# A change to a kernel

A Trainium2 kernel in raw Bass for eight cores. Each change is traced through the code before it is run; then its result is given, and at the end why.

## The inputs

From the reference program:

~~~python
D_MODEL = 1024
BATCH = 1
SEQ = 512
DEPTH = 1
DEC_BATCH = 1
DEC_SEQ = 32
PAST_LEN = 512
CHUNK = 64
EPS = 1e-6
GLA_HEADS = 4
GLA_DK = 128
GLA_DV = 256
GLA_RANK = 16
GLA_TAU = 16.0
SWA_HEADS = 16
SWA_KV_HEADS = 2
SWA_HD = 64
SWA_GROUP = SWA_HEADS // SWA_KV_HEADS
WINDOW = 128
WIN_CHUNKS = WINDOW // CHUNK
D_FF = 2816
GLA_QK_W = GLA_HEADS * GLA_DK
GLA_V_W = GLA_HEADS * GLA_DV
SWA_Q_W = SWA_HEADS * SWA_HD
SWA_KV_W = SWA_KV_HEADS * SWA_HD
SPLITS = (GLA_QK_W, GLA_QK_W, GLA_V_W, GLA_V_W, GLA_RANK,
          SWA_Q_W, SWA_KV_W, SWA_KV_W, D_MODEL, D_MODEL)
IN_W = sum(SPLITS)
kernel_name = "hybrid_gla_swa_macaron_stream_step"
_drawn_inputs = setup_inputs
def setup_inputs(seed: int = 0) -> dict:
    key = jax.random.key(seed)
    ks = jax.random.split(key, 24)
    f32 = jnp.float32
    def nrm(k, shape, scale):
        return jax.random.normal(k, shape, f32) * scale
    L = DEPTH
    return {
        "x_prompt": nrm(ks[0], (BATCH, SEQ, D_MODEL), 1.0),
        "x_sample": nrm(ks[1], (DEC_BATCH, DEC_SEQ, D_MODEL), 1.0),
        "state_gla": nrm(ks[2], (L, DEC_BATCH, GLA_HEADS, GLA_DK, GLA_DV), 1.0),
        "cache_swa_k": nrm(ks[3], (L, DEC_BATCH, WINDOW, SWA_KV_HEADS, SWA_HD), 1.0),
        "cache_swa_v": nrm(ks[4], (L, DEC_BATCH, WINDOW, SWA_KV_HEADS, SWA_HD), 1.0),
        "norm_ffn1": 1.0 + nrm(ks[5], (L, D_MODEL), 0.02),
        "w_ffn1_in": nrm(ks[6], (L, D_MODEL, 2 * D_FF), D_MODEL ** -0.5),
        "w_ffn1_out": nrm(ks[7], (L, D_FF, D_MODEL), D_FF ** -0.5),
        "norm_mix": 1.0 + nrm(ks[8], (L, D_MODEL), 0.02),
        "w_in": nrm(ks[9], (L, D_MODEL, IN_W), D_MODEL ** -0.5),
        "w_gla_gate_up": nrm(ks[10], (L, GLA_RANK, GLA_QK_W), GLA_RANK ** -0.5),
        "b_gla_gate": nrm(ks[11], (L, GLA_QK_W), 0.1),
        "gla_norm": 1.0 + nrm(ks[12], (L, GLA_DV), 0.02),
        "swa_sinks": nrm(ks[13], (L, SWA_HEADS), 0.5),
        "w_branch_gla": nrm(ks[14], (L, GLA_V_W, D_MODEL), GLA_V_W ** -0.5),
        "w_branch_swa": nrm(ks[15], (L, SWA_Q_W, D_MODEL), SWA_Q_W ** -0.5),
        "w_out": nrm(ks[16], (L, D_MODEL, D_MODEL), D_MODEL ** -0.5),
        "norm_ffn2": 1.0 + nrm(ks[17], (L, D_MODEL), 0.02),
        "w_ffn2_in": nrm(ks[18], (L, D_MODEL, 2 * D_FF), D_MODEL ** -0.5),
        "w_ffn2_out": nrm(ks[19], (L, D_FF, D_MODEL), D_FF ** -0.5),
        "norm_final": 1.0 + nrm(ks[20], (D_MODEL,), 0.02),
    }
def setup_inputs(seed=0):
    import zlib
    import numpy as np
    out = dict(_drawn_inputs(seed))
    spreads = {}
    factors = {'norm_ffn1': 4.602,
     'gla_norm': 53.244,
     'swa_sinks': 200.0,
     'norm_ffn2': 20.745,
     'norm_final': 25.809,
     'w_branch_swa': 20.127}
    for name, (base, spread) in spreads.items():
        noise = np.random.default_rng([zlib.crc32(name.encode()), seed]).standard_normal(out[name].shape)
        drawn = base * np.exp(spread * noise) if base else spread * noise
        out[name] = __import__('jax').numpy.asarray(drawn.astype(out[name].dtype))
    for name, factor in factors.items():
        out[name] = (out[name] * factor).astype(out[name].dtype)
    return out
~~~

## The kernel

This version passes the check below. Parts that the changes do not touch are left out, as marked.

~~~python
from contextlib import ExitStack
import concourse.bass as bass
from concourse import mybir
import numpy as np
ALU = mybir.AluOpType
ACT = mybir.ActivationFunctionType
F32 = mybir.dt.float32
F32R = mybir.dt.float32r
AX_X = mybir.AxisListType.X
NCORES = 8
P = 128
D = 1024
KD = D // P
NP, NS = 512, 32
T = NP
OWN = NP // NCORES
PRE = T - OWN
NO = OWN + NS
DFF = 2816
KF = DFF // P
EPS = 1e-6
GH, GDK, GDV, GRANK = 4, 128, 256, 16
GTAU = 16.0
SH, SKV, SHD, WIN = 16, 2, 64, 128
SG = SH // SKV
KEYS_O, KEYS_S = WIN + OWN, WIN + NS
# ... lines 27 to 30 left out
NT = T // P
# ... lines 32 to 37 left out
K_WIN = K_LM + NLV * (NO // 2)
# ... lines 39 to 45 left out
STEPS_O, STEPS_S = SG // 2, 2
NSTEP = STEPS_O + STEPS_S
NG = G_SINK + 2 * NSTEP
FO_SPLIT = ((0, 8), (8, 7), (15, 7))
UC = KD * P
BC = 512
KT_UNIT = UC // BC
NB = D // BC
HB = BC // 2
# ... lines 55 to 91 left out
def program_order():
    steps, unit, block = [], 0, 0
    def add(kind, name, n_units=0):
# ... lines 95 to 114 left out
    for kind, name in MIX_ORDER:
# ... lines 116 to 137 left out
STEPS, N_UNITS = program_order()
# ... lines 139 to 159 left out
    bank, before, last, count = [], [], {}, [0, 0]
# ... lines 161 to 168 left out
BANK, BEFORE = bank_order()
# ... lines 170 to 191 left out
RAW_SLOT = slots({0: RAW, **dict(zip(U_GROW, RAW_GROWN))})
PART_SLOT = slots({0: WPARTS, U_LATE: WPARTS_LATE}, NATIVE)
# ... lines 194 to 207 left out
def build(nc, a, outs):
    (x_in, w_f1i, w_f1o, w_mix, w_f2, table, vectors, state_in, cache_kT, cache_vT, cache_v, rows_gla,
         rows_fin) = a
    o_y, o_state, o_kp, o_vp, o_ks, o_vs = outs
    with ExitStack() as ctx:
        def sem(name):
            return ctx.enter_context(nc.semaphore(name))
# ... lines 215 to 217 left out
            def place(self, name, shape, dt=F32):
                size = (int(np.prod(shape[1:])) * 4 + 31) // 32 * 32
                assert self.at + size <= self.end, (name, self.at + size - self.end)
                t = nc.alloc_sbuf_tensor_at(name, shape, dt, offset=self.at)
                self.at += size
                return t
# ... lines 224 to 240 left out
        xt = whole.place("xt", [NO, D])
        state = whole.place("state", [P, GH, GDV])
        gup = whole.place("gup", [3 * 2 * GRANK, GH * GDK], F32R)
        small = whole.place("small", [P, 88])
# ... lines 245 to 247 left out
        X, XSIZE = whole.at, KD * T * 4
# ... lines 249 to 264 left out
        gv = r.place("gv", [P, 2, NT, GDV])
# ... lines 266 to 269 left out
        kdT = r.place("kdT", [P, GH, NT, P])
# ... lines 271 to 273 left out
        LATE2 = r.at
        kst_o = r.place("kst_o", [P, SKV, KEYS_O])
        kst_s = r.place("kst_s", [P, SKV, KEYS_S])
        vkeys = r.place("vkeys", [P, 3, P])
# ... lines 278 to 285 stand in the diff
        bo = r.place("bo", [P, GH, NO])
        osum = r.place("osum", [P, KD, NO])
        OSHL = r.at
        osHL = r.place("osHL", [P, KD, 2, NO], F32R)
        gA = r.place("gA", [NO, D])
        gB = r.place("gB", [NO, D])
# ... lines 292 to 294 left out
        ob = instead(OB, "ob", [NO, GH, GDV])
# ... lines 296 to 318 left out
        fin_row = r.place("fin_row", [NO, D])
        r = Region(SQS, 2 * T * 4)
        gla_row = r.place("gla_row", [NO, GDV])
        junk = r.place("junk", [NO, BC])
        qtok = junk
        hidt = Region(FP, 2 * T * 4).place("hidt", [NO, 2, HB])
        hid2 = Region(HID2, HID + HIDSIZE - HID2).place("hid2", [P, KF, 2, NO], F32R)
        ident, ones = tab[:, K_ID:K_ID + P], tab[:, K_ONE:K_ONE + P]
        eps, one = tab[:, K_EPS:K_EPS + 1], tab[:, K_1:K_1 + 1]
        win_mask = tab[:, K_WIN:K_WIN + KEYS_O]
# ... lines 329 to 337 stand in the diff
        s_const = sem("s_const")
        s_vec = sem("s_vec")
        s_x = [sem(f"s_x{i}") for i in range(KD // 2)]
        s_raw = [sem(f"s_raw{i}") for i in range(RAW + sum(RAW_GROWN))]
# ... lines 342 to 344 left out
        s_unit = sem("s_unit")
# ... lines 346 to 350 left out
        s_fin_row = sem("s_fin_row")
        s_h = sem("s_h")
        s_high = sem("s_high")
        s_state = sem("s_state")
        s_warm = sem("s_warm")
        s_sq = sem("s_sq")
        s_nrm = sem("s_nrm")
# ... lines 358 to 363 stand in the diff
        s_tanh = sem("s_tanh")
        s_hid = sem("s_hid")
        s_hO = sem("s_hO")
        s_mixin = sem("s_mixin")
# ... lines 368 to 376 left out
        s_gx = sem("s_gx")
        s_A = sem("s_A")
        s_srs = sem("s_srs")
# ... lines 380 to 391 stand in the diff
        def arrived(u):
            s, _, turn = RAW_SLOT[u]
            return s_raw[s], 16 * turn
        def parts(u):
            return wH[PART_SLOT[u][0]], wL[PART_SLOT[u][0]]
        def emptied(kind, name, blocks=1):
            return s_free, BLOCK_OF[kind, name] + blocks
        attention = [(kind, name) for kind, name, units, _ in STEPS if not units and kind not in NO_BLOCK]
        def filled(kind, name):
            if (kind, name) in UNITS_OF:
                return s_unit, UNITS_OF[kind, name][-1] + 1
            return s_att, attention.index((kind, name)) + 1
# ... lines 404 to 411 left out
        def gate_raw(u):
            r = raw[RAW_SLOT[u][0]][:, 0:KD * GRANK].rearrange("p (k r) -> p k r", k=KD)
            return r.unsqueeze(2).broadcast_to([P, KD, 3, GRANK])
        def gate_up_raw(u):
            return raw[RAW_SLOT[u][0]][0:3 * 2 * GRANK, KD * GRANK:KD * GRANK + GH * GDK]
        def halves(x, f, late):
            return x.rearrange("p h (a t f) -> p h a t f", t=2, f=f)[:, :, :, late, :]
        def level_tokens(f):
# ... lines 420 to 428 stand in the diff
            def load(u):
                s, prev, _ = RAW_SLOT[u]
                n = unit_cols(u)
# ... lines 432 to 441 left out
                if prev in NATIVE:
                    sp.wait_ge(s_unit, prev + 1)
                elif prev is not None:
                    sp.wait_ge(*parted(prev))
                elif s >= RAW:
                    grown = [i for i in range(len(RAW_GROWN)) if s >= RAW + sum(RAW_GROWN[:i])][-1]
                    sp.wait_ge(*emptied(*FREED_BY[grown], 2 if FREED_BY[grown][0] in TWO_BLOCKS else 1))
                sp.dma_start(raw[s][:, 0:n], src).then_inc(s_raw[s], 16)
            sp.dma_start(vec[:, :], vectors).then_inc(s_vec, 16)
            load(0)
            load(1)
            for i in range(2, KD // 2):
# ... lines 454 to 462 stand in the diff
            for u in range(N_UNITS):
                if u == U_MIX:
                    gate = gate_columns(parts(u)[0], u)
                    pool.wait_ge(s_wH, SPLIT_RANK[u])
                    pool.tensor_tensor(gate[:, :, :, 1], gate_raw(u), gate[:, :, :, 0].bitcast(F32), ALU.subtract
                                       ).then_inc(s_gate_low, 1)
                    pool.wait_ge(s_gate_low, 1)
                    pool.tensor_tensor(gup[:, :], gate_up_raw(u), gup[:, :].bitcast(F32), ALU.subtract
                                       ).then_inc(s_low_pool, 1)
                elif low_on_pool(u) and u not in NATIVE:
                    n = unit_cols(u)
                    high, low = parts(u)
                    pool.wait_ge(s_wH, SPLIT_RANK[u])
                    pool.tensor_tensor(low[:, 0:n], raw[RAW_SLOT[u][0]][:, 0:n], high[:, 0:n].bitcast(F32),
                                       ALU.subtract).then_inc(s_low_pool, 1)
        @block.tensor
        def _(pe):
            def mm(out, lhsT, rhs, start=True, stop=True):
                return pe.matmul(out, lhsT, rhs, start=start, stop=stop, skip_group_check=True)
# ... lines 482 to 485 left out
            def three(out, u, c, xH, xL, start, stop):
                high, low = (w[:, c * P:(c + 1) * P] for w in parts(u))
# ... lines 488 to 490 left out
            def full_block(b, units, xH, xL, split=((0, KD),), ready=None):
                out = bank_free(b)
                last = split[-1][0] + split[-1][1]
                for u, (k0, n) in zip(units, split):
                    pe.wait_ge(*parted(u))
                    for k in range(k0, k0 + n):
                        if ready is not None:
                            pe.wait_ge(ready[0], ready[1] + k + 1)
                        m = three(out[:, :], u, k - k0, xH[:, k], xL[:, k], k == 0, k == last - 1)
                    m.then_inc(s_unit, 1)
            def window_block(b, u):
                out = bank_free(b)
                pe.wait_ge(*parted(u))
                for k in range(KD):
                    m = three(out[:, S0:T], u, k, hH[:, k, S0:T], hL[:, k, S0:T], k == 0, k == KD - 1)
                m.then_inc(s_unit, 1)
            def own_part(b, u, part, last, xHL, k0, ready):
                out = bank_free(b) if part == 0 else banks[BANK[b]]
                high, low = parts(u)
                pe.wait_ge(*parted(u))
                if ready is not None:
                    pe.wait_ge(*ready)
                for i in range(KT_UNIT):
                    k, cols = k0 + i, slice(i * BC, (i + 1) * BC)
                    mm(out[0:NO, :], xHL[:, k, 0], high[:, cols], start=(part == 0 and i == 0), stop=False)
# ... lines 516 to 521 stand in the diff
                if ready is not None:
                    pe.wait_ge(*ready)
                for i in range(KT_UNIT):
                    m = mm(out[0:NO, :], x[:, k0 + i], raw[RAW_SLOT[u][0]][:, i * BC:(i + 1) * BC], start=False,
                           stop=(last and i == KT_UNIT - 1))
                m.then_inc(s_unit, 1)
            def features(b, x, tiles):
                out = bank_free(b)
                for i, c in enumerate(tiles):
                    m = pe.transpose(out[:, i * NO:(i + 1) * NO], x[:, c * P:(c + 1) * P], ident[0:NO, 0:NO])
                m.then_inc(s_att, 1)
            def norm(n):
                pe.wait_ge(s_acc, (KD - 1) * (n + 1))
                if n:
                    pe.wait_ge(s_rstd, n)
                mm(norm_bank[:, :], ones, sqsum[:, :]).then_inc(s_nrm, 1)
            def first_blocks():
# ... lines 539 to 541 left out
                def low_of_x(k):
                    pe.wait_ge(s_h, k + 1)
                    for u in range(2):
                        m = mm(banks[u][:, :], parts(u)[0][:, k * P:(k + 1) * P], hL[:, k], start=False,
                               stop=(k == KD - 1))
                        if k == KD - 1:
                            m.then_inc(s_unit, 1)
                def low_of_w(u, k):
                    if k == 0:
                        pe.wait_ge(*parted(u))
# ... lines 552 to 569 left out
            for kind, name, units, b in STEPS:
# ... lines 571 to 582 left out
                elif kind == "GLR":
                    out = bank_free(b)
                    u, rows = units[0], 3 * 2 * GRANK
                    pe.wait_ge(*parted(u))
# ... lines 587 to 591 left out
                    m.then_inc(s_unit, 1)
# ... lines 593 to 597 left out
                elif kind in PARTED:
                    part, last = name[1], name[1] == PARTS[kind] - 1
                    half = min(part * NB // (KD // KT_UNIT), NB - 1)
                    k0 = part * KT_UNIT
                    x, x32, ready = {
                        "BS": (osHL, osum, (s_os, 1)),
                        "BG": (ogHL, og32, emptied("OG", half)),
                        "WO": (mHL, m32, emptied("MT", half)),
                        "F2I": (hO, osum, (s_xt, half + 1)),
                        "F2O": (hid2, None, emptied("HT", part)),
                    }.get(kind, (hO, hO32, (s_hO, 1)))
                    if kind in ("BG", "WO"):
                        k0 = part // 2 * KT_UNIT
                    if units[0] in NATIVE:
# ... lines 612 to 617 stand in the diff
                    pe.wait_ge(s_xf, 1)
                    out = bank_free(b)
                    for i in range(BC // P):
                        m = pe.transpose(out[0:NO, i * P:(i + 1) * P], xf[:, name * (BC // P) + i], ident)
                    m.then_inc(s_att, 1)
                elif kind == "QT":
                    pe.wait_ge(*emptied("SQ", name))
                    features(b, qtok, range(BC // P))
                elif kind == "GT":
                    pe.wait_ge(*emptied("GQ", 0))
# ... lines 628 to 634 left out
                elif kind == "XT":
                    pe.wait_ge(*emptied("WO", name))
                    features(b, xt, range(4 * name, 4 * name + 4))
                elif kind == "HT":
                    pe.wait_ge(*emptied("F2I", name))
                    features(b, hidt[:, name % 2], range(HB // P))
                elif kind == "VK":
                    pe.wait_ge(*emptied("SV", 0))
# ... lines 643 to 646 left out
                elif kind == "LG":
                    pe.wait_ge(*emptied("GLR", 0))
                    mm(bank_free(b)[:, :], gup[:, name * P:(name + 1) * P], glr[:, :]).then_inc(s_att, 1)
# ... lines 650 to 656 left out
                elif kind == "VT":
                    pe.wait_ge(*emptied("GV", name))
                    out = bank_free(b)
                    for t in range(NT):
                        n = min(P, PRE - t * P)
                        pe.transpose(out[0:n, t * P:(t + 1) * P], vtmp[:, name % 2, t * P:t * P + n], ident)
                    out = bank_free(b + 1)
                    pe.transpose(out[0:NO, 0:P], vtmp[:, name % 2, T:T + NO], ident).then_inc(s_att, 1)
                elif kind == "PS":
                    pe.wait_ge(*emptied("PT", name))
# ... lines 667 to 673 stand in the diff
                    keys, _ = attention_shape(name)
                    if name < STEPS_O:
                        q, k = qo[:, 2 * name:2 * name + 2, :], kst_o
                        pe.wait_ge(*emptied("QT", name // 2))
                    else:
                        q, k = qs[:, 4 * (name - STEPS_O):4 * (name - STEPS_O) + 4, :], kst_s
                        pe.wait_ge(*emptied("QT", name - STEPS_O))
                    pe.wait_ge(s_kst, 1)
                    mm(bank_free(b)[:, 0:SKV * keys], q.rearrange("p j t -> p (j t)"),
                       k[:, :, :].rearrange("p g k -> p (g k)")).then_inc(s_att, 1)
                elif kind == "PR":
                    keys, rest = attention_shape(name)
                    pe.wait_ge(s_pr, name + 1)
                    out = bank_free(b)
                    for g in range(SKV):
                        for i, n in enumerate((WIN, rest)):
                            m = pe.transpose(out[0:n, (2 * g + i) * P:(2 * g + i + 1) * P],
# ... lines 691 to 704 stand in the diff
                    pe.transpose(bank_free(b)[:, 0:P], otok[:, :], ident).then_inc(s_att, 1)
                elif kind == "DG":
                    pe.wait_ge(s_gx, 1)
                    out = bank_free(b)
                    for h in range(GH):
                        m = mm(out[0:NO, h * NO:(h + 1) * NO], kg[:, h], qg[:, h])
# ... lines 711 to 723 left out
                elif kind == "OX":
                    pe.wait_ge(s_A, name + 1)
                    pe.wait_ge(*emptied("KT", 0))
                    pe.wait_ge(*emptied("VT", 2 * name + 1, 2))
                    pe.wait_ge(*emptied("PS", name))
# ... lines 729 to 733 left out
                    mm(out[:, 0:GDV], kdTo[0:NO, name], v).then_inc(s_att, 1)
        @block.scalar
        def _(act):
            links = 0
            def link(ins):
                nonlocal links
                links += 1
                ins.then_inc(s_act, 1)
                act.wait_ge(s_act, links)
            def split(u):
                if u in NATIVE:
                    return
                s, prev, _ = PART_SLOT[u]
                n = unit_cols(u)
                act.wait_ge(*arrived(u))
                if prev is not None:
                    act.wait_ge(s_unit, prev + 1)
                elif s >= WPARTS:
                    act.wait_ge(s_unit, U_LAST_FULL + 1)
                if u == U_MIX:
                    act.activation(gate_columns(wH[s], u)[:, :, :, 0], gate_raw(u), ACT.Copy)
                    rows = slice(2 * 2 * GRANK, 3 * 2 * GRANK)
                    act.wait_ge(s_gate_zero, 1)
                    act.activation(gup[rows, :], gate_up_raw(u)[rows], ACT.Copy).then_inc(s_wH, 1)
                    return
                act.activation(wH[s][:, 0:n], raw[RAW_SLOT[u][0]][:, 0:n], ACT.Copy).then_inc(s_wH, 1)
            def square(n, k):
# ... lines 761 to 770 stand in the diff
                act.activation(rstd[:, :], rstd[:, :], ACT.Exp, scale=-0.5).then_inc(s_rstd, 1)
            for i in range(2):
                act.dma_start(xT[:, 2 * i:2 * i + 2, :], x_in[:, 2 * i:2 * i + 2, :]).then_inc(s_x[i], 16)
            act.preload_act_table_set("natural_log_exp_and_others")
            split(0)
            act.wait_ge(s_vec, 16)
            for k in range(KD):
                act.wait_ge(s_x[k // 2], 16)
                act.activation(hH[:, k], xT[:, k], ACT.Copy, scale=vec[:, G_FFN1 + k:G_FFN1 + k + 1]
# ... lines 780 to 788 left out
            for kind, name, units, b in STEPS:
                for u in units:
                    for v in SPLITS_AT[u]:
                        split(v)
                if kind == "F1I" and name[1] == 0:
                    act.wait_ge(*emptied(kind, name))
                    act.activation(ft[:, :], fg[:, :], ACT.Tanh, scale=0.5).then_inc(s_tanh, 1)
                elif kind == "F1O":
                    if name == 0:
                        act.preload_act_table_set("natural_log_exp_and_others")
# ... lines 799 to 804 stand in the diff
                                   ).then_inc(s_xsq, 1)
                    act.wait_ge(s_xsq, (0 if kind == "WO" else NB) + name[0] + 1)
                elif kind == "F2I" and name[1] == PARTS[kind] - 1:
                    if name[0]:
                        act.wait_ge(*emptied("F2I", name[0] - 1))
                    act.wait_ge(s_half, 1)
                    act.wait_ge(*filled("F2I", name[0]))
                    act.activation(ft[0:NO, 0:HB], banks[BANK[b]][0:NO, 0:HB], ACT.Tanh, scale=rs_half
                                   ).then_inc(s_tanh, 1)
                    if name[0] == NF2 - 1:
                        act.preload_act_table_set("natural_log_exp_and_others")
                elif kind == "NM":
                    if name == 0:
# ... lines 818 to 825 stand in the diff
                    all_rstd(1)
                    act.wait_ge(s_unit, U_MIX)
                    act.dma_start(cvc[:, :], cache_v).then_inc(s_mixin, 16)
                    act.dma_start(state[:, :, :], state_in).then_inc(s_state, 16)
                    for g in range(SKV):
# ... lines 831 to 838 stand in the diff
                        act.dma_start(out_p, new[:, KEYS_O - WIN:KEYS_O]).then_inc(s_out, 16)
                        act.dma_start(out_s[:, WIN - NS:WIN], new[:, KEYS_O:NWIN]).then_inc(s_out, 16)
                        act.dma_start(out_s[:, 0:WIN - NS], src[:, NS:WIN]).then_inc(s_out, 16)
                elif kind == "SP":
                    act.wait_ge(*emptied("LG", name))
                    la = la2[name % 2]
                    link(act.activation(la1[:, :], la[:, :], ACT.Abs))
                    link(act.activation(la1[:, :], la1[:, :], ACT.Exp, scale=-1.0))
                    act.activation(la1[:, :], la1[:, :], ACT.Ln, bias=one).then_inc(s_sp, 1)
                elif kind == "DE":
                    act.wait_ge(s_gb, name + 1)
                    act.activation(kdec[:, name % 2, 0:PRE], gb[:, name % 2, 0:PRE], ACT.Exp, scale=-1.0 / GTAU,
                                   bias=nb[:, name:name + 1]).then_inc(s_kde, 1)
                elif kind == "GE":
                    act.wait_ge(s_gd, 1)
                    act.activation(lev[:, :, :, :], lev[:, :, :, :], ACT.Exp, scale=1.0 / GTAU)
                    act.activation(qeb[:, :, :], bo[:, :, :], ACT.Exp, scale=1.0 / GTAU)
                    act.activation(kdo[:, :, :], kdo[:, :, :], ACT.Exp, scale=1.0 / GTAU).then_inc(s_ge, 1)
                elif kind == "EX":
                    keys, _ = attention_shape(name)
                    act.wait_ge(s_nm, name + 1)
                    if name >= 2:
# ... lines 861 to 872 stand in the diff
                elif kind == "GN":
                    link(act.activation(sln[0:NO], ssq[0:NO], ACT.Ln, scale=1.0 / GDV, bias=eps[0:NO]))
                    act.activation(srs[0:NO], sln[0:NO], ACT.Exp, scale=-0.5).then_inc(s_srs, 1)
                    act.wait_ge(*emptied("OX", GH - 1, 2))
                    act.dma_start(o_state, state[:, :, :]).then_inc(s_out, 16)
                    act.dma_start(fin_row[:, :], rows_fin).then_inc(s_fin_row, 16)
                elif kind == "TH":
                    gate, src, dst = (("GR", go, tgo), ("GB", gB, gB), ("GA", gA, gA))[name]
                    act.wait_ge(*emptied(gate, NB - 1))
                    act.activation(dst[:, :], src[:, :], ACT.Tanh, scale=0.5).then_inc(s_gate, 1)
# ... lines 883 to 885 left out
        def _(dve):
            links = 0
            def link(ins):
                nonlocal links
                links += 1
                ins.then_inc(s_dve, 1)
                dve.wait_ge(s_dve, links)
            def empty(ins, b):
                ins.then_inc(s_free, 1)
                dve.wait_ge(s_free, b + 1)
            def copy(dst, src):
                return dve.tensor_scalar(dst, src, 1.0, None, ALU.mult)
            def low(u):
# ... lines 899 to 901 left out
                high, part = parts(u)
# ... lines 903 to 905 left out
            def split_in(k, gain):
                g = vec[:, gain + k:gain + k + 1]
                link(dve.tensor_scalar(hH[:, k], xT[:, k], g, None, ALU.mult))
                dve.scalar_tensor_tensor(out=hL[:, k], in0=xT[:, k], scalar=g, in1=hH[:, k].bitcast(F32),
                                         op0=ALU.mult, op1=ALU.subtract).then_inc(s_h, 1)
            def add_squares(n, k):
                dve.wait_ge(s_sq, KD * n + k + 1)
                dve.tensor_tensor(sqsum[:, :], sqsum[:, :], sqs[:, k % 2, :], ALU.add).then_inc(s_acc, 1)
# ... lines 914 to 924 left out
            def all_parts(xHL, signal):
                link(copy(xHL[:, :, 0], osum[:, :, :]))
                dve.tensor_tensor(xHL[:, :, 1], osum[:, :, :], xHL[:, :, 0].bitcast(F32), ALU.subtract
                                  ).then_inc(signal, 1)
# ... lines 929 to 938 left out
            low(0)
            for k in range(KD):
                if k == 1:
                    low(1)
                dve.wait_ge(s_high, k + 1)
                dve.scalar_tensor_tensor(out=hL[:, k], in0=xT[:, k], scalar=vec[:, G_FFN1 + k:G_FFN1 + k + 1],
                                         in1=hH[:, k].bitcast(F32), op0=ALU.mult, op1=ALU.subtract
# ... lines 946 to 951 stand in the diff
                    for v in LOWS_AT[u]:
                        low(v)
                if kind in PARTED:
                    if name[1] < PARTS[kind] - 1:
                        continue
                    name = name[0]
                    cols = slice(name * BC, (name + 1) * BC)
                if kind == "F2I" and name == 0:
                    dve.wait_ge(s_rstd, 3)
                    dve.tensor_tensor(rs_2, rs, rs, ALU.mult)
                    dve.tensor_scalar(rs_half, rs, 0.5, None, ALU.mult).then_inc(s_half, 1)
                    dve.wait_ge(s_half, 1)
                if kind == "NM":
                    if name == 0:
                        dve.wait_ge(s_rstd, 1)
                    elif name == 1:
                        add_squares(1, KD - 1)
                        dve.tensor_copy(xf[:, :, 0:OWN], xT[:, :, PRE:T])
                        dve.tensor_copy(xf[:, :, OWN:NO], xT[:, :, S0:W0]).then_inc(s_xf, 1)
# ... lines 971 to 977 stand in the diff
                        link(dve.tensor_tensor(osum[:, :, :], osum[:, :, :], vec[:, G_MIX:G_MIX + KD].unsqueeze(2)
                                               .broadcast_to([P, KD, NO]), ALU.mult))
                        for q in range(NB):
                            k = slice(2 * q * KT_UNIT, (2 * q + 1) * KT_UNIT)
                            k32 = slice((2 * q + 1) * KT_UNIT, (2 * q + 2) * KT_UNIT)
                            link(copy(hO[:, k, 0], osum[:, k]))
                            dve.tensor_tensor(hO[:, k, 1], osum[:, k], hO[:, k, 0].bitcast(F32), ALU.subtract)
# ... lines 985 to 1000 stand in the diff
                    dve.wait_ge(*filled(kind, name))
                if kind == "F1I":
                    j, up = name
                    if not up:
                        empty(dve.tensor_tensor(fg[:, :], out[:, :], rstd[:, :], ALU.mult), b)
                    else:
                        empty(dve.tensor_tensor(fp[:, :], out[:, :], rstd[:, :], ALU.mult), b)
                        dve.wait_ge(s_tanh, j + 1)
                        link(dve.scalar_tensor_tensor(out=fs[:, :], in0=ft[:, :], scalar=1.0, in1=fg[:, :],
                                                      op0=ALU.add, op1=ALU.mult))
# ... lines 1011 to 1067 left out
                elif kind == "GK":
                    dve.tensor_tensor(gk[:, name % 2], out[:, :], rstd[:, :], ALU.mult)
                    dve.tensor_tensor(kg[:, name, 0:OWN], out[:, PRE:T], rstd[:, PRE:T], ALU.mult)
                    empty(dve.tensor_tensor(kg[:, name, OWN:NO], out[:, S0:W0], rstd[:, S0:W0], ALU.mult), b)
                elif kind == "GV":
                    v = vtmp[:, name % 2]
                    dve.tensor_tensor(v[:, 0:T], out[:, :], rstd[:, :], ALU.mult)
                    dve.tensor_tensor(v[:, T:T + OWN], out[:, PRE:T], rstd[:, PRE:T], ALU.mult)
                    empty(dve.tensor_tensor(v[:, T + OWN:T + NO], out[:, S0:W0], rstd[:, S0:W0], ALU.mult), b)
                elif kind in ("SQ", "GQ"):
# ... lines 1078 to 1086 stand in the diff
                elif kind in ("GR", "GA", "GB"):
                    empty(copy({"GR": go, "GA": gA, "GB": gB}[kind][:, cols], out[0:NO, :]), b)
                elif kind == "BS":
                    dve.wait_ge(s_gate, 2)
                    empty(dve.scalar_tensor_tensor(out=mB[:, cols], in0=gB[:, cols], scalar=1.0, in1=out[0:NO, :],
                                                   op0=ALU.add, op1=ALU.mult), b)
                elif kind == "BG":
                    dve.wait_ge(s_gate, 3)
                    empty(dve.scalar_tensor_tensor(out=fs[0:NO, :], in0=gA[:, cols], scalar=1.0, in1=out[0:NO, :],
                                                   op0=ALU.add, op1=ALU.mult), b)
                    dve.tensor_tensor(mB[:, cols], fs[0:NO, :], mB[:, cols], ALU.add).then_inc(s_m, 1)
                    dve.wait_ge(s_m, name + 1)
# ... lines 1099 to 1109 stand in the diff
                    link(dve.scalar_tensor_tensor(out=la[:, :], in0=la[:, :], scalar=0.0, in1=la1[:, :],
                                                  op0=ALU.min, op1=ALU.subtract))
                    link(dve.tensor_tensor_scan(gb[:, name % 2], tab[:, K_RST:K_RST + T], la[:, :], 0.0, ALU.mult,
                                                ALU.add))
                    dve.tensor_scalar(nb[:, name:name + 1], gb[:, name % 2, PRE - 1:PRE], 1.0 / GTAU, None, ALU.mult)
                    gather(bo[:, name], gb[:, name % 2]).then_inc(s_gb, 1)
                elif kind == "KD":
                    dve.wait_ge(s_kde, name + 1)
                    dve.tensor_tensor(kdec[:, name % 2, 0:PRE], kdec[:, name % 2, 0:PRE], gk[:, name % 2, 0:PRE],
# ... lines 1119 to 1127 left out
                elif kind == "VT":
                    c = slice(name % 2 * P, (name % 2 + 1) * P)
                    n = PRE - (NT - 1) * P
                    dve.tensor_copy(gv[:, name // 2 % 2, 0:NT - 1, c],
                                    out[:, 0:(NT - 1) * P].rearrange("p (t d) -> p t d", d=P))
                    empty(dve.tensor_copy(gv[0:n, name // 2 % 2, NT - 1, c], out[0:n, (NT - 1) * P:NT * P]), b)
                    empty(dve.tensor_copy(gvo[0:NO, name * P:(name + 1) * P], banks[BANK[b + 1]][0:NO, 0:P]), b + 1)
                elif kind == "PS":
                    dve.wait_ge(s_state, 16)
                    empty(dve.scalar_tensor_tensor(out=state[:, name], in0=state[:, name],
                                                   scalar=tab[:, K_FIRST:K_FIRST + 1], in1=out[:, 0:GDV],
                                                   op0=ALU.mult, op1=ALU.add), b)
# ... lines 1140 to 1157 stand in the diff
                    dve.tensor_copy(pts[:, name % 2, :, 0, :], turned[:, :, 0, :])
# ... lines 1159 to 1165 stand in the diff
                elif kind == "OT":
                    if name < STEPS_O:
                        dst, t = osum[:, 2 * name:2 * name + 2, 0:OWN], OWN
                    else:
                        s = name - STEPS_O
                        dst, t = osum[:, 4 * s:4 * s + 4, OWN:NO], NS
                    empty(copy(dst, out[:, 0:P].rearrange("p (j t) -> p j t", t=t)), b)
                    if name == NSTEP - 1:
# ... lines 1174 to 1243 left out
def core_table(core):
# ... lines 1245 to 1254 left out
    kept = (np.arange(P) >= OWN) == (core == 0)
# ... lines 1256 to 1265 left out
def mixing_units(w_in, w_bgla, w_bswa, w_out, gate_up):
# ... lines 1267 to 1274 left out
    units = []
    for name in MIX_UNITS:
        kind = name[:2]
        if kind == "GL":
            units.append(gate)
        elif kind in first:
# ... lines 1281 to 1290 left out
def ffn2_units(w_in, w_out):
    units = []
# ... lines 1293 to 1298 left out
def vector_columns(norm_ffn1, norm_mix, norm_ffn2, b_gate, sinks):
    cols = [v.reshape(-1, P).T for v in (norm_ffn1, norm_mix, norm_ffn2, b_gate)]
# ... lines 1301 to 1304 left out
    return np.concatenate(cols, axis=1)
_OUTS = [(NO, D), (P, GH, GDV), (P, WIN), (P, WIN), (P, WIN), (P, WIN)]
def kernel(x_prompt, x_sample, state_gla, cache_swa_k, cache_swa_v, norm_ffn1, w_ffn1_in, w_ffn1_out, norm_mix, w_in,
# ... lines 1308 to 1330 left out
    for core in range(NCORES):
# ... lines 1332 to 1340 left out
    outs = [nc.dram_tensor(f"out_{i}", shape, F32, kind="ExternalOutput").ap() for i, shape in enumerate(_OUTS)]
# ... lines 1342 to 1353 left out
~~~

## The check

Each version is built for the chip and then run in the instruction-level simulator with its race detector on. The run must end, and the outputs must be finite and agree with the reference within bounds. A version can fail by a data race, a semaphore race, a deadlock, NaN or inf, wrong values, a read of memory that it has not written, or a refusal by the build. The simulator fills memory that was never written with NaN and refuses most reads of bytes that still belong to an earlier tile.

## Change 1, to the kernel above

~~~diff
--- before.py
+++ after.py
@@ -278,8 +278,8 @@
         cvc = r.place("cvc", [P, P])
         qo = r.place("qo", [P, SG, OWN])
         qs = r.place("qs", [P, SG, NS])
-        smax = r.place("smax", [P, 2, SKV * (KEYS_O + 1)])
-        probs = r.place("probs", [P, 2, SKV, KEYS_O + 1])
+        smax = r.place("smax", [P, 2, SKV * KEYS_O])
+        probs = r.place("probs", [P, 2, SKV, KEYS_O])
         pts = r.place("pts", [P, 2, SKV, 2, P])
         qg = r.place("qg", [P, GH, NO])
         kg = r.place("kg", [P, GH, NO])
@@ -329,9 +329,9 @@
         eL, ssq, sln, srs = (small[:, 4 * i:4 * i + 4] for i in range(4))
         nb = small[:, 20:24]
         xsq, rs, rs_half, rs_2 = (small[0:NO, c:c + n] for c, n in ((80, 2), (82, 1), (83, 1), (84, 1)))
-        xsum = small[0:NO, 85:86]
-        rden = small[:, 28:30]
-        top, den = (small[:, 30 + 2 * NSTEP * i:30 + 2 * NSTEP * (i + 1)] for i in range(2))
+        xsum, xsq_last, mean_first = (small[0:NO, c:c + 1] for c in (85, 86, 87))
+        mx, rden = small[:, 26:28], small[:, 28:30]
+        nmax, esum, den, negsink = (small[:, 30 + 2 * NSTEP * i:30 + 2 * NSTEP * (i + 1)] for i in range(4))
         sink = vec[:, G_SINK:G_SINK + 2 * NSTEP]
         banks = [ctx.enter_context(nc.psum_tensor(f"bank{i}", [P, 512], F32)) for i in range(RING + OWN_BANKS)]
         norm_bank = ctx.enter_context(nc.psum_tensor("norm_bank", [P, 512], F32))
@@ -358,6 +358,9 @@
         s_acc = sem("s_acc")
         s_xsq = sem("s_xsq")
         s_xsum = sem("s_xsum")
+        s_cols = sem("s_cols")
+        s_first_cols = sem("s_first_cols")
+        s_scaled = sem("s_scaled")
         s_half = sem("s_half")
         s_xf = sem("s_xf")
         s_rstd = sem("s_rstd")
@@ -380,12 +383,12 @@
         s_obn = sem("s_obn")
         s_gate = sem("s_gate")
         s_nm = sem("s_nm")
-        s_sink = sem("s_sink")
         s_pr = sem("s_pr")
         s_m = sem("s_m")
         s_xt = sem("s_xt")
         s_os = sem("s_os")
         s_y = sem("s_y")
+        s_y_last = sem("s_y_last")
         s_out = sem("s_out")
         def parted(u):
             return (s_low_pool if low_on_pool(u) else s_low_dve), LOW_RANK[u]
@@ -420,9 +423,6 @@
             return OWN if f == OWN // 2 else NO
         def attention_shape(s):
             return (KEYS_O, OWN) if s < STEPS_O else (KEYS_S, NS)
-        def logits(s):
-            keys, _ = attention_shape(s)
-            return smax[:, s % 2, 0:SKV * (keys + 1)].rearrange("p (g k) -> p g k", g=SKV)
         block = ctx.enter_context(nc.Block())
         @block.sync
         def _(sp):
@@ -454,9 +454,8 @@
                 sp.dma_start(xT[:, 2 * i:2 * i + 2, :], x_in[:, 2 * i:2 * i + 2, :]).then_inc(s_x[i], 16)
             for u in range(2, N_UNITS):
                 load(u)
-            for q in range(NB):
-                sp.wait_ge(s_y, q + 1)
-                sp.dma_start(o_y[:, q * BC:(q + 1) * BC], xt[:, q * BC:(q + 1) * BC]).then_inc(s_out, 16)
+            sp.wait_ge(s_y_last, 1)
+            sp.dma_start(o_y[:, BC:D], fin_row[:, BC:D]).then_inc(s_out, 16)
             sp.wait_ge(s_out, 16 * (7 + NB))
         @block.gpsimd
         def _(pool):
@@ -516,6 +515,18 @@
                     mm(out[0:NO, :], xHL[:, k, 1], high[:, cols], start=False, stop=False)
                     m = mm(out[0:NO, :], xHL[:, k, 0], low[:, cols], start=False, stop=(last and i == KT_UNIT - 1))
                 m.then_inc(s_unit, 1)
+            def last_part(b, u, xHL, k0, ready):
+                out, (high, low) = banks[BANK[b]], parts(u)
+                pe.wait_ge(*parted(u))
+                pe.wait_ge(*ready)
+                for half, signal in enumerate((s_cols, s_unit)):
+                    to = slice(half * HB, (half + 1) * HB)
+                    for i in range(KT_UNIT):
+                        cols = slice(i * BC + half * HB, i * BC + (half + 1) * HB)
+                        mm(out[0:NO, to], xHL[:, k0 + i, 0], high[:, cols], start=False, stop=False)
+                        mm(out[0:NO, to], xHL[:, k0 + i, 1], high[:, cols], start=False, stop=False)
+                        m = mm(out[0:NO, to], xHL[:, k0 + i, 0], low[:, cols], start=False, stop=(i == KT_UNIT - 1))
+                    m.then_inc(signal, 1)
             def native_part(b, u, last, x, k0, ready):
                 out = banks[BANK[b]]
                 pe.wait_ge(*arrived(u))
@@ -612,6 +623,8 @@
                         if kind not in ("BS", "F2I"):
                             k0 = part // 2 * KT_UNIT
                         native_part(b, units[0], last, x32, k0, ready)
+                    elif units[0] == N_UNITS - 1:
+                        last_part(b, units[0], x, k0, ready)
                     else:
                         own_part(b, units[0], part, last, x, k0, ready)
                 elif kind == "XI":
@@ -667,7 +680,8 @@
                     pe.wait_ge(*emptied("VT", 2 * name + 1, 2))
                     out = bank_free(b)
                     for t in range(NT):
-                        m = mm(out[:, 0:GDV], kdT[:, name, t, :], gv[:, name % 2, t, :], start=(t == 0),
+                        n = min(P, PRE - t * P)
+                        m = mm(out[:, 0:GDV], kdT[0:n, name, t, :], gv[0:n, name % 2, t, :], start=(t == 0),
                                stop=(t == NT - 1))
                     m.then_inc(s_att, 1)
                 elif kind == "SC":
@@ -691,14 +705,15 @@
                                              probs[:, name % 2, g, i * WIN:i * WIN + n], ident)
                     m.then_inc(s_att, 1)
                 elif kind == "AV":
+                    keys, rest = attention_shape(name)
                     pe.wait_ge(*emptied("PR", name))
                     pe.wait_ge(*emptied("VK", 0))
                     v = (vkeys[:, 0], vkeys[:, 1]) if name < STEPS_O else (cvc, vkeys[:, 2])
                     out = bank_free(b)
                     for g in range(SKV):
-                        for i in range(2):
-                            m = mm(out[:, g * SHD:(g + 1) * SHD], pts[:, name % 2, g, i, :],
-                                   v[i][:, g * SHD:(g + 1) * SHD], start=(i == 0), stop=(i == 1))
+                        for i, n in enumerate((WIN, rest)):
+                            m = mm(out[:, g * SHD:(g + 1) * SHD], pts[0:n, name % 2, g, i, :],
+                                   v[i][0:n, g * SHD:(g + 1) * SHD], start=(i == 0), stop=(i == 1))
                     m.then_inc(s_att, 1)
                 elif kind == "OT":
                     pe.wait_ge(*emptied("AV", name))
@@ -761,10 +776,6 @@
                 if k >= 3:
                     act.wait_ge(s_acc, (KD - 1) * n + k - 2)
                 act.activation(sqs[:, k % 2, :] if k else sqsum[:, :], xT[:, k], ACT.Square).then_inc(s_sq, 1)
-            def sink_logits(s):
-                keys, _ = attention_shape(s)
-                return act.activation(logits(s)[:, :, keys:keys + 1], sink[:, 2 * s:2 * s + 2].unsqueeze(2), ACT.Copy,
-                                      scale=-1.0)
             def all_rstd(n):
                 act.wait_ge(s_nrm, n + 1)
                 link(act.activation(rstd[:, :], norm_bank[:, :], ACT.Ln, scale=1.0 / D, bias=eps))
@@ -799,6 +810,13 @@
                     act.wait_ge(*emptied(kind, name))
                     square(1, name)
                 elif kind in ("WO", "F2O") and name[1] == PARTS[kind] - 1:
+                    if name[0] and kind == "F2O":
+                        act.wait_ge(s_first_cols, 1)
+                        act.activation(junk[:, 0:HB], xt[:, BC:BC + HB], ACT.Square, accum_out=xsq[:, 1:2]
+                                       ).then_inc(s_xsq, 1)
+                        act.wait_ge(*emptied(kind, name[0]))
+                        link(act.activation(junk[:, HB:BC], xt[:, BC + HB:D], ACT.Square, accum_out=xsq_last))
+                        continue
                     act.wait_ge(*emptied(kind, name[0]))
                     cols = slice(name[0] * BC, (name[0] + 1) * BC)
                     act.activation(junk[:, :], xt[:, cols], ACT.Square, accum_out=xsq[:, name[0]:name[0] + 1]
@@ -818,8 +836,17 @@
                         all_rstd(name)
                     elif name > 1:
                         act.wait_ge(s_xsum, name - 1)
-                        link(act.activation(rs, xsum, ACT.Ln, scale=1.0 / D, bias=eps[0:NO]))
+                        if name == 2:
+                            link(act.activation(rs, xsum, ACT.Ln, scale=1.0 / D, bias=eps[0:NO]))
+                        else:
+                            link(act.activation(rs, xsq_last, ACT.Ln, scale=1.0 / D, bias=mean_first))
                         act.activation(rs, rs, ACT.Exp, scale=-0.5).then_inc(s_rstd, 1)
+                        if name == 3:
+                            act.wait_ge(s_scaled, 1)
+                            act.wait_ge(s_rstd, 4)
+                            act.activation(fin_row[:, 0:BC], fin_row[:, 0:BC], ACT.Copy, scale=rs).then_inc(s_y, 1)
+                            act.wait_ge(s_y, 1)
+                            act.dma_start(o_y[:, 0:BC], fin_row[:, 0:BC]).then_inc(s_out, 16)
                         if name == 2:
                             act.preload_act_table_set("exp_and_others")
                 elif kind == "RS":
@@ -831,8 +858,6 @@
                         rows = slice(g * SHD, (g + 1) * SHD)
                         act.dma_start(kst_s[rows, g, 0:WIN], cache_kT[rows, :]).then_inc(s_mixin, 16)
                     act.dma_start(gla_row[:, :], rows_gla).then_inc(s_gla_row, 16)
-                    for step in range(2):
-                        sink_logits(step).then_inc(s_sink, 1)
                 elif kind == "VK":
                     act.wait_ge(*emptied("SV", 0))
                     for new, src, out_p, out_s in ((kT, cache_kT, o_kp, o_ks), (vw, cache_vT, o_vp, o_vs)):
@@ -861,12 +886,10 @@
                         act.wait_ge(*filled("PR", name - 2))
                     for g in range(SKV):
                         c = 2 * name + g
-                        m = act.activation(probs[:, name % 2, g, 0:keys + 1], logits(name)[:, g], ACT.Exp, scale=-1.0,
-                                           bias=top[:, c:c + 1], accum_out=den[:, c:c + 1])
-                    if name + 2 < NSTEP:
-                        link(m)
-                        m = sink_logits(name + 2)
-                    m.then_inc(s_pr, 1)
+                        act.activation(probs[:, name % 2, g, 0:keys], smax[:, name % 2, g * keys:(g + 1) * keys],
+                                       ACT.Exp, scale=SHD ** -0.5, bias=nmax[:, c:c + 1], accum_out=den[:, c:c + 1])
+                    c = slice(2 * name, 2 * name + 2)
+                    act.activation(esum[:, c], esum[:, c], ACT.Exp).then_inc(s_pr, 1)
                 elif kind == "OQ":
                     act.wait_ge(*emptied("OX", name))
                     link(act.activation(junk[:, 0:GDV], ob[:, name], ACT.Square, accum_out=ssq[0:NO, name:name + 1]))
@@ -946,6 +969,7 @@
                                          ).then_inc(s_h, 1)
             for k in range(1, KD):
                 add_squares(0, k)
+            link(dve.tensor_scalar(negsink, sink, -1.0, None, ALU.mult))
             dve.wait_ge(s_const, 16)
             for kind, name, units, b in STEPS:
                 for u in units:
@@ -971,7 +995,6 @@
                         for k in (kst_o, kst_s):
                             dve.memset(k[0:SHD, 1, :], 0.0)
                             dve.memset(k[SHD:P, 0, :], 0.0)
-                        dve.memset(vkeys[:, 1:3, :], 0.0)
                         dve.wait_ge(s_rstd, 2)
                         normed(slice(0, OWN), slice(PRE, T))
                         link(normed(slice(OWN, NO), slice(S0, W0)))
@@ -985,16 +1008,28 @@
                             m = dve.tensor_copy(hO32[:, q * KT_UNIT:(q + 1) * KT_UNIT], osum[:, k32])
                         m.then_inc(s_hO, 1)
                         link(dve.memset(lev[:, 0, :, OWN:NO], MASKED))
+                    elif name == 2:
+                        dve.wait_ge(s_xsq, NB)
+                        dve.tensor_tensor(xsum, xsq[:, 0:1], xsq[:, 1:2], ALU.add).then_inc(s_xsum, 1)
                     else:
-                        dve.wait_ge(s_xsq, NB * (name - 1))
-                        dve.tensor_tensor(xsum, xsq[:, 0:1], xsq[:, 1:2], ALU.add).then_inc(s_xsum, 1)
-                    if name == 3:
                         dve.wait_ge(s_rstd, 4)
-                        dve.wait_ge(s_fin_row, 16)
-                        for q in range(NB):
-                            c = slice(q * BC, (q + 1) * BC)
-                            dve.scalar_tensor_tensor(out=xt[:, c], in0=xt[:, c], scalar=rs, in1=fin_row[:, c],
-                                                     op0=ALU.mult, op1=ALU.mult).then_inc(s_y, 1)
+                        dve.tensor_scalar(fin_row[:, BC:D], fin_row[:, BC:D], rs, None, ALU.mult).then_inc(s_y_last, 1)
+                    continue
+                if kind == "F2O" and name == NB - 1:
+                    out = banks[BANK[b]]
+                    dve.wait_ge(s_fin_row, 16)
+                    dve.tensor_tensor(fin_row[:, 0:BC], xt[:, 0:BC], fin_row[:, 0:BC], ALU.mult).then_inc(s_scaled, 1)
+                    dve.wait_ge(s_cols, 1)
+                    dve.scalar_tensor_tensor(out=xt[:, BC:BC + HB], in0=out[0:NO, 0:HB], scalar=0.25,
+                                             in1=xt[:, BC:BC + HB], op0=ALU.mult, op1=ALU.add).then_inc(s_first_cols, 1)
+                    dve.wait_ge(*filled(kind, name))
+                    empty(dve.scalar_tensor_tensor(out=xt[:, BC + HB:D], in0=out[0:NO, HB:BC], scalar=0.25,
+                                                   in1=xt[:, BC + HB:D], op0=ALU.mult, op1=ALU.add), b)
+                    dve.wait_ge(s_xsq, 2 * NB)
+                    link(dve.tensor_tensor(xsum, xsq[:, 0:1], xsq[:, 1:2], ALU.add))
+                    dve.tensor_scalar(mean_first, xsum, 1.0 / D, EPS, ALU.mult, ALU.add).then_inc(s_xsum, 1)
+                    dve.wait_ge(s_first_cols, 1)
+                    link(dve.tensor_tensor(fin_row[:, BC:D], xt[:, BC:D], fin_row[:, BC:D], ALU.mult))
                     continue
                 if kind not in NO_BLOCK:
                     out = banks[BANK[b]]
@@ -1078,9 +1113,8 @@
                     empty(copy(qtok[:, :], out[0:NO, :]), b)
                 elif kind == "QT":
                     q = out[:, 0:4 * NO].rearrange("p (j t) -> p j t", j=4)
-                    dve.tensor_scalar(qo[:, 4 * name:4 * name + 4], q[:, :, 0:OWN], -SHD ** -0.5, None, ALU.mult)
-                    empty(dve.tensor_scalar(qs[:, 4 * name:4 * name + 4], q[:, :, OWN:NO], -SHD ** -0.5, None, ALU.mult),
-                          b)
+                    copy(qo[:, 4 * name:4 * name + 4], q[:, :, 0:OWN])
+                    empty(copy(qs[:, 4 * name:4 * name + 4], q[:, :, OWN:NO]), b)
                 elif kind == "GT":
                     empty(dve.tensor_scalar(qg[:, :, :], out[:, 0:4 * NO].rearrange("p (h t) -> p h t", h=GH),
                                             GDK ** -0.5, None, ALU.mult), b)
@@ -1099,11 +1133,6 @@
                 elif kind == "LG":
                     empty(dve.tensor_scalar(la2[name % 2][:, :], out[:, :], vec[:, G_BG + name:G_BG + name + 1], None,
                                             ALU.add), b)
-                    if name == 0:
-                        n = PRE - (NT - 1) * P
-                        dve.memset(pts[:, :, :, 1, :], 0.0)
-                        dve.memset(kdT[n:P, :, NT - 1, :], 0.0)
-                        dve.memset(gv[n:P, :, NT - 1, :], 0.0)
                 elif kind == "LA":
                     la = la2[name % 2]
                     dve.wait_ge(s_sp, name + 1)
@@ -1140,18 +1169,19 @@
                 elif kind == "SC":
                     keys, _ = attention_shape(name)
                     scores = out[:, 0:SKV * keys].rearrange("p (g k) -> p g k", g=SKV)
-                    kept = logits(name)
+                    kept = smax[:, name % 2, 0:SKV * keys].rearrange("p (g k) -> p g k", g=SKV)
                     c = slice(2 * name, 2 * name + 2)
                     if name >= 2:
                         dve.wait_ge(s_pr, name - 1)
+                    if name < STEPS_O:
+                        empty(dve.tensor_tensor(kept, scores, win_mask.unsqueeze(1).broadcast_to([P, SKV, keys]),
+                                                ALU.add), b)
                     else:
-                        dve.wait_ge(s_sink, name + 1)
-                    if name < STEPS_O:
-                        empty(dve.tensor_tensor(kept[:, :, 0:keys], scores,
-                                                win_mask.unsqueeze(1).broadcast_to([P, SKV, keys]), ALU.subtract), b)
-                    else:
-                        empty(dve.tensor_copy(kept[:, :, 0:keys], scores), b)
-                    dve.tensor_reduce(top[:, c], kept, AX_X, ALU.min).then_inc(s_nm, 1)
+                        empty(dve.tensor_copy(kept, scores), b)
+                    link(dve.tensor_reduce(mx, kept, AX_X, ALU.max))
+                    link(dve.scalar_tensor_tensor(out=nmax[:, c], in0=mx, scalar=-SHD ** -0.5, in1=negsink[:, c],
+                                                  op0=ALU.mult, op1=ALU.min))
+                    dve.tensor_tensor(esum[:, c], sink[:, c], nmax[:, c], ALU.add).then_inc(s_nm, 1)
                 elif kind == "PR":
                     _, n = attention_shape(name)
                     turned = out[:, :].rearrange("p (g i q) -> p g i q", g=SKV, i=2)
@@ -1159,7 +1189,8 @@
                     empty(dve.tensor_copy(pts[0:n, name % 2, :, 1, :], turned[0:n, :, 1, :]), b)
                 elif kind == "AV":
                     c = slice(2 * name, 2 * name + 2)
-                    link(dve.reciprocal(rden, den[:, c]))
+                    link(dve.tensor_tensor(rden, den[:, c], esum[:, c], ALU.add))
+                    link(dve.reciprocal(rden, rden))
                     empty(dve.tensor_tensor(otok[:, :].rearrange("p (g d) -> p g d", g=SKV),
                                             out[:, 0:P].rearrange("p (g d) -> p g d", g=SKV),
                                             rden.unsqueeze(2).broadcast_to([P, SKV, SHD]), ALU.mult), b)
~~~

### Trace

1. The diff, hunk by hunk.
   - `smax` and `probs` each lose one column per group.
   - `small` gains `xsq_last`, `mean_first`, `mx`, `nmax`, `esum` and `negsink`; `top` goes.
   - `s_cols`, `s_first_cols`, `s_scaled` and `s_y_last` arrive; `s_sink` goes, and so does `logits`.
   - The sync queue stores only the second output half, from `fin_row`.
   - `last_part` computes the last unit in two 256-column halves of one bank.
   - PS and AV contract over the written rows only, and the zeroing memsets go.
   - `sink_logits` goes; ACT squares the last block in two pieces, uses a new bias in NM 3, and scales and stores the first output half.
   - EX uses `scale=SHD ** -0.5` and `bias=nmax`, and exponentiates `esum`.
   - DVE computes `negsink`, has a new F2O branch and a new NM 3, copies q unscaled in QT, and has new SC and AV arithmetic.

2. Columns of `small`. `SG` = 8, so `STEPS_O` = 4 and `NSTEP` = 6. The four arrays of 12 occupy 30..77. `mx` is 26..27, `rden` 28..29, `xsq` 80..81, `rs` 82, `xsum` 85, and the two new ones 86 and 87. The tile has 88 columns. `nb` ends at 23, so none of these overlap.

3. Sizes. `smax` was 2*386*4 = 3088 bytes, rounded to 3104; it is now 3072. `probs` shrinks equally, so later places move down 64 bytes. Some overlay definitions are left out and cannot be compared; the printed placements only shrink.

4. Sink arithmetic. `negsink` is written through `link` before the STEPS loop. Its source lies in `vec`; DVE has already waited on `s_high`, whose increments come from ACT after `act.wait_ge(s_vec, 16)`. SC forms `mx`, then nmax = min(-mx/8, -sink), then sink+nmax, with a link between each dependent pair. The exponents are at most zero, so sinks scaled by 200 do not overflow. When the sink wins, `esum` is 1; otherwise the largest probability is 1. The denominator `den + esum` is positive. The sign reversal is consistent: q lost its minus sign, the mask moved from `subtract` to `add`, and `min` became `max`.

5. Does dropping `s_sink` leave SC 0 or 1 unordered? Its job was to wait for ACT writes into `smax`, which no longer exist. For name 2, `dve.wait_ge(s_pr, 1)` covers EX 0's reads of slot 0; name 5 waits for 4, EX 3, slot 1. `s_pr` now sits on the `esum` activation, the last of three on ACT's strict FIFO. `den` reaches DVE through `s_pr`, PR, then AV. That ordering holds.

6. Removed memsets. `PRE` = 448, so PS uses n = 128, 128, 128, 64. VT writes `gv[0:n, ..., NT - 1, c]` with n = 64, matching the read. The old memset covered `kdT[n:P]`, so rows 0:64 belong to the PT writer, whose lines are left out. AV reads `pts[0:n, ..., 1]` with n = 64 or 32, and PR writes `pts[0:n, ..., 1, :]`. In both PS and AV, stationary and moving operands start at partition 0 with the same K. `attention_shape` returns rest as its second value, so PR's `_, n` agrees with AV. The rows of `vkeys` are written in omitted lines; the read now covers just 64 or 32 of them.

7. Counts at the tail. WO takes `s_xsq` to 2 and F2O 0 to 3. F2O 1's first square takes it to 4, and DVE waits for `2 * NB` = 4. `s_xsum` is 1 in NM 2 and 2 from F2O 1; NM 3 on ACT waits for `name - 1` = 2. `s_rstd` reaches 4 in NM 3. `s_out` gets 6 stores in VK, 1 for `o_state`, one from ACT and one from sync: 16*9, equal to `16 * (7 + NB)`. No circular wait appears: PE raises `s_cols` without needing anything from DVE's new branch.

8. Values at the tail. xsum = xsq0 + xsq1 covers columns 0..767, `mean_first` = xsum/D + EPS, and Ln adds xsq_last/D. All 1024 columns are counted once. `fin_row[:, 0:BC]` is multiplied before `s_scaled`, and ACT waits on that. The second half is multiplied under a link, and then by `rs` after `s_rstd` 4. The values are right.

9. Now `last_part`. `out` is `banks[BANK[b]]`, and each bank is `nc.psum_tensor(..., [P, 512], F32)`: 2 KiB per partition, exactly one PSUM bank. Half 0 writes `out[0:96, 0:256]` with 2*3 = 6 matmuls, and its last one increments `s_cols`. Half 1 follows at once on PE, with 6 matmuls into `out[0:96, 256:512]` and no wait between; its last one increments `s_unit`.

10. On DVE: `dve.wait_ge(s_cols, 1)`, then `scalar_tensor_tensor(... in0=out[0:NO, 0:HB] ...)`, and only afterwards `dve.wait_ge(*filled(kind, name))`. Is that read ordered against the half-1 writes? `s_cols` says half 0 is complete and nothing about half 1. PE waits on nothing from DVE before half 1. So DVE reads partitions 0..95 of the bank while PE writes the same partitions of the same bank, in other columns.

11. Do disjoint columns excuse it? The Trainium skill's PSUM page says no: two engines on one bank and 32-partition quadrant at the same time raise `PSUM_COLLISION`, with different columns of the bank included, and accesses must be guarded by bank and quadrant rather than by address. Quadrants 0, 1 and 2 are all shared here. Six matmuls of 256 columns remain when `s_cols` fires, so overlap is the expected schedule and is the very purpose of the split.

12. The second read, `out[0:NO, HB:BC]`, follows `filled`, so it is safe. The ACT squares read `xt` in SBUF, not PSUM. Only the first read is exposed.

13. Weighing. The attention rewrite, the partial contractions, the counts and the output stores hold on the printed lines. The one fault is the unordered access pair on the last F2O bank, between `s_cols` and `s_unit`. The bytes are disjoint, so a purely byte-wise detector would let it through; a bank-wise one should report it. The forecast is a PSUM bank conflict, that is, a data race.

Verdict before the run: it fails with a data race (chance of passing: 30 in 100).

### Result

The version failed with a data race.

~~~text
PsumBankConflict: PSUM bank conflict (core 0): DVE READ(bank6) and the earlier PE WRITE(bank6) both use PSUM bank 6, partitions 0-31, and nothing orders them: the earlier instruction is PE instruction #2792 and engine DVE is only synchronized with PE instructions through #2786.
Prior Instruction I-4379 :  PE Matmult out=[dt.float32@bank6_set+256:[[512, 96], [1, 256]]] in=[dt.float32r@wL5_138_set+768:[[1024, 128], [1, 256]], dt.float32r@hid2_143_set+4032:[[4224, 128], [1, 96]]] start_tensor_calc=False stop_tensor_calc=True tile_size=(128, 128) tile_position=(0, 0)  update:S[s_unit]++1
Current Instruction I-6505 : DVE TensorScalarPtr wait:S[s_cols]>=1 out=[dt.float32@xt_70_set+512:[[1024, 96], [1, 256]]] in=[dt.float32@bank6_set:[[512, 96], [1, 256]], 0.25, dt.float32@xt_70_set+512:[[1024, 96], [1, 256]]] op0=AluOpType.mult reverse0=False op1=AluOpType.add reverse1=False apply_transpose=False is_tensor_scalar_addr=False is_scalar_tensor_tensor=True is_tensor_tensor_scan=False negate_second_output=False  update:S[s_first_cols]++1
~~~

## Trying a fix

Step 10 found it. PE #2792 is the last half-1 matmul, `bank6+256`, raising `s_unit`; DVE's read holds only `s_cols`, PE #2786. With both halves in one bank and the early read kept, the bank must change hands between halves. A PE wait on `s_first_cols` orders half 1 after the read and leaves ACT's first square beside it.

~~~diff
--- before.py
+++ after.py
@@ -521,4 +521,6 @@
                 pe.wait_ge(*ready)
                 for half, signal in enumerate((s_cols, s_unit)):
+                    if half:
+                        pe.wait_ge(s_first_cols, 1)
                     to = slice(half * HB, (half + 1) * HB)
                     for i in range(KT_UNIT):
~~~

DVE's read raises `s_first_cols` on completion, so all six half-1 matmuls follow it, and the second read already waits for `s_unit`. The new wait could deadlock only if DVE needed half 1 before that read; it needs `s_fin_row` and `s_cols`, neither of which depends on half 1. No count or space changes. A fault in the attention rewrite or the tail, hidden by the first report, is the remaining risk. Chance of passing: 88 in 100.

The patched version passed the check.

The run confirms that the wait closes the reported pair and brings no deadlock; the patched version was not run on a chip. It cures the fault, because half 1 cannot start before DVE's read has completed. It gives up the overlap of half 1 with that read, and half 1 now also waits behind `s_fin_row` and the `s_scaled` multiply. ACT's first square may still run beside half 1.

## Why change 1 failed

The deciding rule is the Trainium skill's PSUM page: two engines must be ordered by bank and 32-partition quadrant, even at disjoint columns. Before change 1, the last unit ran through `own_part`, whose only increment was on its final matmul, and DVE read after `filled`.

A chip would be harmed if the accesses overlapped: that page reports `PSUM_COLLISION` and mostly wrong read data for such pairs. The failing version on a chip was not run.

The trace in hindsight. The forecast before the first run was right. Steps 9 to 11 decided it, and step 9's count of six matmuls in half 1 agrees with the two instruction numbers in the message.

Step 6 is false in "the read now covers just 64 or 32 of them": `vkeys[:, 0]` is still read over `WIN` = 128 rows for the first four steps; only planes 1 and 2 shrink to 64 and 32.

The result settles step 13's doubt about a byte-wise detector: the check goes by bank and partitions. Parts of steps 3 and 6 rested on left-out lines (overlays, the writers of `kdT` and `vkeys`), as did step 4's `s_high` increment. The patched version passed with the attention rewrite, the partial contractions and the new tail in place, which agrees with step 13 on them, though no run tested any of them alone.

To carry over. When a change signals part of a PSUM bank early so that another engine can read it, check whether PE still writes that bank and quadrant after the signal without first waiting for that read; disjoint columns do not order the pair.
